# Transformer encoder block: two attention kinds, output projection, squared-ReLU MLP

A Trainium2 kernel in Tile, and a series of changes to it. Each change is traced through the code, then its result is given.

The kernel runs one encoder block over a 512-row sample batch `S_` and a 256-row prompt batch `P_`. Each operand of the projections, attention products and MLP is split into a high and a low F32R part, and `mm3` issues three matmuls per product into `acc` tiles in PSUM; ScalarE, VectorE and GpSimd do the evacuation, norms, rope and softmax. Python generators yield costs, `pace` interleaves attention with projections by those costs, and `defer` postpones transposes until a later `tick` or `flush`. Large SBUF tiles share the 28 slots of the `heap` tag, weights from `load_w` rotate through three `raw`, `whi` and `wlo` slots, and PSUM is divided into four `acc` and four `att` tiles. Tracked dependencies between accesses order the engines, and a slot passes on only after every access to its earlier tile.

## The inputs

The reference program's inputs, by name, type and shape:

~~~text
x_prompt: float32 [1, 256, 1024]
x_sample: float32 [1, 512, 1024]
norm_attn: float32 [1, 1024]
w_in: float32 [1, 1024, 2304]
q_norm_a: float32 [1, 64]
k_norm_a: float32 [1, 64]
q_norm_b: float32 [1, 64]
k_norm_b: float32 [1, 64]
sink_b: float32 [1, 8]
out_norm_a: float32 [1, 512]
out_norm_b: float32 [1, 512]
w_o: float32 [1, 1024, 1024]
norm_mlp: float32 [1, 1024]
w_up: float32 [1, 1024, 4096]
w_down: float32 [1, 4096, 1024]
~~~

## The kernel

This version passes the check below.

~~~python
from contextlib import ExitStack
import concourse.bass as bass
import concourse.tile as tile
from concourse import mybir
from concourse._compat import with_exitstack
from concourse.masks import make_identity
F32 = mybir.dt.float32
F32R = mybir.dt.float32r
AF = mybir.ActivationFunctionType
ALU = mybir.AluOpType
AX = mybir.AxisListType
P = 128
D = 1024
HD = 64
NF = 32
FC = 4
EPS = 1e-6
BIG = 1e30
NHEAP = 28
NW = 3
NPR = 4
LAT = 8.0
MM, TR = 0.216, 0.109
RATIO = 1.4, 1.4, 0.65, 1.1
NT2 = 4
@with_exitstack
def tile_encoder(ctx: ExitStack, tc: tile.TileContext, a):
    nc = tc.nc
    sb = ctx.enter_context(tc.tile_pool(name="sb", bufs=1))
    ps = ctx.enter_context(tc.tile_pool(name="ps", bufs=1, space=bass.MemoryType.PSUM))
    def heap(shape, dt, name):
        return sb.tile(shape, dt, tag="heap", name=name, bufs=NHEAP)
    def acc(name):
        return ps.tile([P, 512], F32, tag="acc", name=name, bufs=4)
    def att(name):
        return ps.tile([P, 512], F32, tag="att", name=name, bufs=4)
    ident = sb.tile([P, P], F32, name="ident")
    make_identity(nc, ident)
    mhalf = sb.tile([P, 8], F32, name="mhalf")
    nc.gpsimd.memset(mhalf, -0.5)
    rx = sb.tile([P, 6], F32, name="rx")
    ones = sb.tile([P, 1], F32, name="ones")
    nc.gpsimd.memset(ones, 1.0)
    gat = sb.tile([P, 8], F32, name="gat")
    nc.sync.dma_start(gat, a["gat"])
    def rsqrt_mean(out, ss, n, tmp):
        w = ss.shape[-1]
        nc.vector.tensor_scalar(tmp, ss, 1.0 / n, EPS, op0=ALU.mult, op1=ALU.add)
        nc.gpsimd.tensor_tensor(out, tmp, mhalf[:, :w], op=ALU.pow)
    clk = [0.0]
    later = []
    def tick(c):
        clk[0] += c
        while later and later[0][0] <= clk[0]:
            later.pop(0)[1]()
    def defer(dt, f):
        later.append((clk[0] + dt, f))
    def flush():
        while later:
            later.pop(0)[1]()
    def run(s):
        for c in s:
            tick(c)
    def pace(main, fill, ratio):
        f = 0.0
        for c in main:
            tick(c)
            f += c * ratio
            while f > 0:
                d = next(fill, 0)
                if not d:
                    break
                tick(d)
                f -= d
    def until(fill, done):
        while not done():
            c = next(fill)
            tick(c if c else 1.0)
    def split(raw, hi, lo):
        nc.scalar.activation(hi, raw, AF.Copy)
        nc.vector.tensor_sub(lo, raw, hi.bitcast(F32))
    def load_w(src, shape, name):
        with tc.high_priority(offset=600):
            raw = sb.tile(shape, F32, tag="raw", name=name + "r", bufs=3)
            hi = sb.tile(shape, F32R, tag="whi", name=name + "h", bufs=NW)
            lo = sb.tile(shape, F32R, tag="wlo", name=name + "l", bufs=NW)
            nc.sync.dma_start(raw, src)
            split(raw, hi, lo)
        return hi, lo
    def load_xT(b, u, nk, n):
        name = f"xT{b.nm}{u}"
        raw = sb.tile([P, nk, n], F32, tag="raw", name=name + "r", bufs=3)
        hi = heap([P, nk, n], F32R, name + "h")
        lo = heap([P, nk, n], F32R, name + "l")
        nc.sync.dma_start(raw, a["xT" + b.nm][u])
        for j in range(nk):
            k = u * nk + j
            g = gat[:, k:k + 1]
            nc.scalar.activation(hi[:, j], raw[:, j], AF.Copy, scale=g)
            nc.vector.scalar_tensor_tensor(lo[:, j], raw[:, j], g, hi[:, j].bitcast(F32),
                                           op0=ALU.mult, op1=ALU.subtract)
        if u == 0:
            b.xq = heap([P, nk, n], F32, name + "q")
            nc.scalar.activation(b.xq, raw, AF.Square)
        else:
            sq = heap([P, nk, n], F32, name + "q")
            nc.scalar.activation(sq, raw, AF.Square)
            nc.gpsimd.tensor_add(b.xq, b.xq, sq)
        return hi, lo
    def mm3(out, xh, xl, wh, wl, start, stop):
        nc.tensor.matmul(out, xh, wh, start=start, stop=False)
        nc.tensor.matmul(out, xh, wl, start=False, stop=False)
        nc.tensor.matmul(out, xl, wh, start=False, stop=stop)
    junk_n = [0]
    def junk(w=512):
        junk_n[0] += 1
        return sb.tile([P, w], F32, tag="t2", name=f"junk{junk_n[0]}", bufs=NT2)
    class Batch:
        def __init__(self):
            self.done = set()
    S_, P_ = Batch(), Batch()
    S_.n, S_.t0, S_.nt, S_.nm = 512, 0, 4, "s"
    P_.n, P_.t0, P_.nt, P_.nm = 256, 4, 2, "p"
    def load_x(b):
        b.xT = []
        per = 1024 // b.n
        for u in range(8 // per):
            b.xT.append(None)
    def xT_unit(b, u):
        per = 1024 // b.n
        b.xT[u] = load_xT(b, u, per, b.n)
    def xT_slice(b, k, t):
        per = 1024 // b.n
        h, l = b.xT[k // per]
        j = k % per
        return h[:, j, t * P:(t + 1) * P], l[:, j, t * P:(t + 1) * P]
    def x_stats(b):
        per = 1024 // b.n
        pt = att(f"xs{b.nm}")
        for t in range(b.nt):
            for j in range(per):
                nc.tensor.matmul(pt[:, t:t + 1], b.xq[:, j, t * P:(t + 1) * P], ones,
                                 start=(t == 0 and j == 0), stop=(t == b.nt - 1 and j == per - 1),
                                 skip_group_check=True)
        tmp = sb.tile([P, 4], F32, tag="sm", name=f"rxt{b.nm}", bufs=2)
        nc.vector.tensor_scalar(tmp[:, :b.nt], pt[:, :b.nt], 1.0 / D, EPS, op0=ALU.mult, op1=ALU.add)
        nc.gpsimd.tensor_tensor(rx[:, b.t0:b.t0 + b.nt], tmp[:, :b.nt], mhalf[:, :b.nt], op=ALU.pow)
    def project(b, c, width, evac, first=False):
        nk = 1024 // width
        per = 1024 // b.n
        pts = None
        for u in range(8 // nk):
            if first:
                for v in range(u * nk // per, ((u + 1) * nk - 1) // per + 1):
                    if b.xT[v] is None:
                        xT_unit(b, v)
            wh, wl = load_w(a[f"w_in{c}"][u], [P, nk, width], f"wi{b.nm}{c}_{u}")
            if pts is None:
                pts = [acc(f"pj{b.nm}{c}_{t}") for t in range(b.nt)]
            for t in range(b.nt):
                for j in range(nk):
                    k = u * nk + j
                    xh, xl = xT_slice(b, k, t)
                    mm3(pts[t][:, :width], xh, xl, wh[:, j], wl[:, j], k == 0, k == 7)
                yield 3 * nk * MM * width / 512
        if first and b is S_:
            tables()
        if first:
            x_stats(b)
        for t in range(b.nt):
            f = evac(t, pts[t])
            if f:
                defer(LAT + 2 * t, f)
        b.done.add(c)
    def head_norm(b, t, pt, nh, name):
        rxt = rx[:, b.t0 + t:b.t0 + t + 1]
        w = nh * HD
        qn = sb.tile([P, 8, HD], F32, tag="t2", name=name, bufs=NT2)
        q2 = qn.rearrange("p h d -> p (h d)")[:, :w]
        nc.scalar.activation(q2, pt[:, :w], AF.Copy)
        sq = junk()[:, :w]
        nc.scalar.activation(sq, q2, AF.Square, scale=rxt)
        sm = sb.tile([P, 3, 8], F32, tag="sm3", name=name + "s", bufs=4)
        nc.vector.reduce_sum(sm[:, 0, :nh], sq.rearrange("p (h d) -> p h d", d=HD), axis=AX.X)
        rsqrt_mean(sm[:, 2, :nh], sm[:, 0, :nh], HD, sm[:, 1, :nh])
        nc.gpsimd.tensor_scalar(sm[:, 0, :nh], sm[:, 2, :nh], rxt, None, op0=ALU.mult)
        nc.vector.tensor_mul(qn[:, :nh], qn[:, :nh],
                             sm[:, 0, :nh, None].to_broadcast([P, nh, HD]))
        return qn
    def rope(t, qn, parts, name):
        tmp = sb.tile([P, 2, 8, 16], F32, tag="rp", name=name, bufs=2)
        for h0, nh, g in parts:
            hs = slice(h0, h0 + nh)
            for i, tab in ((0, T1), (1, T2)):
                nc.gpsimd.tensor_tensor(tmp[:, i, hs], qn[:, hs, 0:16],
                                        tab[:, t, g, None, :].to_broadcast([P, nh, 16]), op=ALU.mult)
        h0, h1 = parts[0][0], parts[-1][0] + parts[-1][1]
        hs = slice(h0, h1)
        nc.gpsimd.tensor_sub(qn[:, hs, 0:8], tmp[:, 0, hs, 0:8], tmp[:, 1, hs, 8:16])
        nc.gpsimd.tensor_add(qn[:, hs, 8:16], tmp[:, 0, hs, 8:16], tmp[:, 1, hs, 0:8])
    def to_T(qn, npair, name):
        pt = att(name)
        for i in range(npair):
            nc.tensor.transpose(pt[:, i * P:(i + 1) * P],
                                qn[:, 2 * i:2 * i + 2].rearrange("p h d -> p (h d)"), ident)
        return pt
    def gained(hi, lo, src, g):
        nc.scalar.activation(hi, src, AF.Copy, scale=gv[:, g:g + 1])
        nc.vector.scalar_tensor_tensor(lo, src, gv[:, g:g + 1], hi.bitcast(F32),
                                       op0=ALU.mult, op1=ALU.subtract)
    def hilo(b, name):
        if b is P_:
            t = heap([P, 2, 2, b.n], F32R, name)
            return t[:, 0], t[:, 1]
        return [heap([P, 2, b.n], F32R, name + x) for x in "hl"]
    def evac_qkA(b, half):
        q = hilo(b, f"qA{b.nm}{half}")
        k = hilo(b, f"kA{b.nm}{half}")
        def evac(t, pt):
            qn = head_norm(b, t, pt, 8, f"qn{b.nm}{half}_{t}")
            rope(t, qn, ((0, 4, 0), (4, 4, 1)), f"rp{b.nm}{half}_{t}")
            def rest():
                pT = to_T(qn, 4, f"qT{b.nm}{half}_{t}").rearrange("p (i n) -> p i n", i=4)
                ts = slice(t * P, (t + 1) * P)
                gained(q[0][:, :, ts], q[1][:, :, ts], pT[:, 0:2], 0)
                gained(k[0][:, :, ts], k[1][:, :, ts], pT[:, 2:4], 1)
            return rest
        return q, k, evac
    def v_split(b, t, pt, vt):
        rxt = rx[:, b.t0 + t:b.t0 + t + 1]
        src = pt.rearrange("p (h d) -> p h d", d=HD)
        nc.scalar.activation(vt[:, :, 0], src, AF.Copy, scale=rxt)
        nc.vector.scalar_tensor_tensor(vt[:, :, 1], src, rxt, vt[:, :, 0].bitcast(F32),
                                       op0=ALU.mult, op1=ALU.subtract)
    def evac_v(b):
        v = []
        def evac(t, pt):
            v.append(heap([P, 8, 2, HD], F32R, f"vA{b.nm}{t}"))
            v_split(b, t, pt, v[t])
        return v, evac
    def evac_qB(b):
        q = [hilo(b, f"qB{b.nm}{i}") for i in range(2)]
        def evac(t, pt):
            qn = head_norm(b, t, pt, 8, f"qnB{b.nm}_{t}")
            rope(t, qn, ((0, 8, 2),), f"rpB{b.nm}_{t}")
            def rest():
                pT = to_T(qn, 4, f"qTB{b.nm}_{t}").rearrange("p (i n) -> p i n", i=4)
                ts = slice(t * P, (t + 1) * P)
                for i in range(2):
                    gained(q[i][0][:, :, ts], q[i][1][:, :, ts], pT[:, 2 * i:2 * i + 2], 2)
            return rest
        return q, evac
    def evac_kvB(b):
        kk = heap([P, 1024], F32R, f"kB{b.nm}")
        vv = kk[:, 512:] if b is P_ else heap([P, 1024], F32R, f"vB{b.nm}")
        k = (kk[:, 0:b.n], kk[:, b.n:2 * b.n])
        v = [vv[:, 256 * t:256 * t + 256].rearrange("p (h x d) -> p h x d", h=2, x=2) for t in range(b.nt)]
        def evac(t, pt):
            qn = head_norm(b, t, pt, 2, f"knB{b.nm}_{t}")
            rope(t, qn, ((0, 2, 3),), f"rkB{b.nm}_{t}")
            v_split(b, t, pt[:, P:2 * P], v[t])
            def rest():
                pT = to_T(qn, 1, f"kTB{b.nm}_{t}")
                ts = slice(t * P, (t + 1) * P)
                gained(k[0][:, ts], k[1][:, ts], pT[:, 0:P], 3)
            return rest
        return k, v, evac
    def attend(b, groups):
        small = b is P_
        steps = [(G, i) for G in groups for i in range(2)]
        state = {}
        def scores(G, i):
            nm, q, k, v, heads, g, kt, mask, col, sink = G
            qt = 2 * g + i
            k0, k1 = kt(qt)
            w = (k1 - k0) * P
            sc = [att(f"sc{nm}_{qt}{j}") for j in range(2)]
            for x, y in ((0, 0), (0, 1), (1, 0)):
                for j in range(2):
                    pr = slice(j * HD, (j + 1) * HD)
                    nc.tensor.matmul(sc[j][:, :w], q[x][pr, qt * P:(qt + 1) * P],
                                     k[y][pr, k0 * P:k1 * P], start=(x + y == 0), stop=(x == 1))
            tts = []
            for j in range(2):
                h = heads[j]
                tt = sb.tile([P, 512], F32, tag="prob", name=f"pr{nm}_{qt}{j}", bufs=NPR)
                nm_ap = NM[:, b.t0 + qt, h:h + 1]
                nc.vector.tensor_tensor_reduce(
                    tt[:, :w], sc[j][:, :w], mask(qt, k0, w), scale=1.0,
                    scalar=BIG if sink is None else sink[:, h - 8:h - 7],
                    op0=ALU.add, op1=ALU.min, accum_out=nm_ap)
                nc.scalar.activation(tt[:, :w], tt[:, :w], AF.Exp, bias=nm_ap, scale=-1.0,
                                     accum_out=LS[:, b.t0 + qt, h:h + 1])
                tts.append(tt)
            state[id(G), i] = tts
            return 6 * MM * w / 512
        def probs_T(G, i):
            nm, q, k, v, heads, g, kt, mask, col, sink = G
            qt = 2 * g + i
            k0, k1 = kt(qt)
            w = (k1 - k0) * P
            lo_k = min(kt(2 * g)[0], kt(2 * g + 1)[0])
            if i == 0:
                if small:
                    both = [heap([P, 2, 2, 256], F32R, f"PT{nm}_{g}{x}") for x in "hl"]
                    PT = [[x[:, j] for x in both] for j in range(2)]
                else:
                    both = None
                    PT = [[heap([P, 4, 256], F32R, f"PT{nm}_{g}{j}{x}") for x in "hl"] for j in range(2)]
                state[id(G)] = PT, both
            PT, both = state[id(G)]
            tts = state[id(G), i]
            qs = slice(i * P, (i + 1) * P)
            ks = slice(k0 - lo_k, k1 - lo_k)
            if small:
                pt = att(f"pt{nm}_{qt}")
                for j in range(2):
                    for kb in range(2):
                        nc.tensor.transpose(pt[:, (2 * j + kb) * P:(2 * j + kb + 1) * P],
                                            tts[j][:, kb * P:(kb + 1) * P], ident)
                src = pt.rearrange("p (i n) -> p i n", n=P)
                hi, lo = (x.rearrange("p j k q -> p (j k) q")[:, :, qs] for x in both)
                nc.scalar.activation(hi, src, AF.Copy)
                nc.vector.tensor_sub(lo, src, hi.bitcast(F32))
            else:
                for j in range(2):
                    pt = att(f"pt{nm}_{qt}{j}")
                    for n in range(k1 - k0):
                        nc.tensor.transpose(pt[:, n * P:(n + 1) * P], tts[j][:, n * P:(n + 1) * P], ident)
                    src = pt[:, :w].rearrange("p (i n) -> p i n", n=P)
                    nc.scalar.activation(PT[j][0][:, ks, qs], src, AF.Copy)
                    nc.vector.tensor_sub(PT[j][1][:, ks, qs], src, PT[j][0][:, ks, qs].bitcast(F32))
            return 2 * (k1 - k0) * TR
        def values(G):
            nm, q, k, v, heads, g, kt, mask, col, sink = G
            PT, _ = state[id(G)]
            lo_k = min(kt(2 * g)[0], kt(2 * g + 1)[0])
            hi_k = max(kt(2 * g)[1], kt(2 * g + 1)[1])
            po = att(f"po{nm}_{g}")
            first = True
            for j in range(2):
                for kb in range(lo_k, hi_k):
                    use = [i for i in range(2) if kt(2 * g + i)[0] <= kb < kt(2 * g + i)[1]]
                    q0, q1 = use[0] * P, (use[-1] + 1) * P
                    for x in range(2):
                        nc.tensor.matmul(po[:, 256 * j + q0:256 * j + q1], v(kb, j),
                                         PT[j][x][:, kb - lo_k, q0:q1], start=first,
                                         stop=(j == 1 and kb == hi_k - 1 and x == 1),
                                         skip_group_check=True)
                        first = False
            oT = sb.tile([P, 512], F32, tag="oT", name=f"oT{nm}_{g}", bufs=2)
            nc.scalar.activation(oT, po, AF.Copy)
            state[id(G), "o"] = oT
            return 4 * (hi_k - lo_k) * TR
        def outs(G):
            nm, q, k, v, heads, g, kt, mask, col, sink = G
            oT = state[id(G), "o"]
            pb = att(f"pb{nm}_{g}")
            for i in range(4):
                nc.tensor.transpose(pb[:, i * P:(i + 1) * P], oT[:, i * P:(i + 1) * P], ident)
            for j in range(2):
                hc = col(heads[j])
                nc.vector.reduce_sum(
                    b.o[heads[j] // 8][:, 2 * g:2 * g + 2, hc * HD:(hc + 1) * HD],
                    pb[:, 256 * j:256 * j + 256].rearrange("p (t x d) -> p t d x", t=2, x=2), axis=AX.X)
            return 4 * TR
        yield scores(*steps[0])
        for n, (G, i) in enumerate(steps):
            c = 0
            if n + 1 < len(steps):
                c += scores(*steps[n + 1])
                yield c
                c = 0
            c += probs_T(G, i)
            if i == 0 and n >= 2:
                c += values(steps[n - 1][0])
            if i == 1 and n >= 3:
                c += outs(steps[n - 2][0])
            yield c
        yield values(groups[-1])
        yield outs(groups[-1])
    def groups_A(b, half, q, k, v):
        for pr in range(2):
            h0 = 4 * half + 2 * pr
            for g in range(b.nt // 2):
                yield (f"{b.nm}A{h0}", (q[0][:, pr], q[1][:, pr]), (k[0][:, pr], k[1][:, pr]),
                       lambda kb, j, h0=h0: v[kb][:, h0 + j].rearrange("p x d -> p (x d)"),
                       (h0, h0 + 1), g, lambda qt: (0, b.nt),
                       lambda qt, k0, w: MA[:, 384 - P * qt:384 - P * qt + w], lambda h: h, None)
    def groups_B(b, q, k, v):
        for pr in range(4):
            qq = q[pr // 2]
            for g in range(b.nt // 2):
                yield (f"{b.nm}B{pr}", (qq[0][:, pr % 2], qq[1][:, pr % 2]), k,
                       lambda kb, j: v[kb][:, j].rearrange("p x d -> p (x d)"),
                       (8 + pr, 12 + pr), g, lambda qt: (max(0, qt - 1), min(b.nt, qt + 2)),
                       lambda qt, k0, w: MB[:, (k0 - qt + 1) * P:(k0 - qt + 1) * P + w],
                       lambda h: h - 8, nsink)
    def mix_norm(b, grp):
        ts = slice(b.t0, b.t0 + b.nt)
        hs = slice(8 * grp, 8 * grp + 8)
        if grp == 1:
            e = sb.tile([P, 4, 8], F32, tag="sink", name=f"e{b.nm}", bufs=1)
            nc.vector.tensor_sub(e[:, :b.nt], NM[:, ts, hs],
                                 nsink[:, None, :].to_broadcast([P, b.nt, 8]))
            nc.scalar.activation(e[:, :b.nt], e[:, :b.nt], AF.Exp)
            nc.vector.tensor_add(LS[:, ts, hs], LS[:, ts, hs], e[:, :b.nt])
        nc.vector.reciprocal(LS[:, ts, hs], LS[:, ts, hs])
        sm = sb.tile([P, 3, 4], F32, tag="smo", name=f"smo{b.nm}{grp}", bufs=2)
        for t in range(b.nt):
            o = b.o[grp][:, t]
            o3 = o.rearrange("p (h d) -> p h d", d=HD)
            nc.vector.tensor_mul(o3, o3, LS[:, b.t0 + t, hs, None].to_broadcast([P, 8, HD]))
            nc.scalar.activation(junk(), o, AF.Square, accum_out=sm[:, 0, t:t + 1])
            rsqrt_mean(sm[:, 2, t:t + 1], sm[:, 0, t:t + 1], 512, sm[:, 1, t:t + 1])
            nc.vector.scalar_tensor_tensor(o, o, sm[:, 2, t:t + 1], go[:, 512 * grp:512 * grp + 512],
                                           op0=ALU.mult, op1=ALU.mult)
    def mix_T(b, grp, t):
        o = b.o[grp][:, t]
        m = heap([P, 2, 4, P], F32R, f"mx{b.nm}{grp}{t}")
        b.mx[t, grp] = m
        pt = att(f"mx{b.nm}{grp}{t}")
        for i in range(4):
            nc.tensor.transpose(pt[:, i * P:(i + 1) * P], o[:, i * P:(i + 1) * P], ident)
        src = pt.rearrange("p (i n) -> p i n", n=P)
        nc.scalar.activation(m[:, 0], src, AF.Copy)
        nc.vector.tensor_sub(m[:, 1], src, m[:, 0].bitcast(F32))
    def out_proj(b):
        b.h = []
        for n in range(2):
            h = sb.tile([P, b.nt, 512], F32, tag="o" + b.nm, name=f"h{b.nm}{n}", bufs=2)
            nc.sync.dma_start(
                h, a["x"][b.t0 * P:(b.t0 + b.nt) * P, n * 512:(n + 1) * 512].rearrange("(t p) d -> p t d", p=P))
            b.h.append(h)
        for n in range(2):
            pts = None
            for u in range(4):
                wh, wl = load_w(a["w_o"][n, u], [P, 2, 512], f"wo{b.nm}{n}_{u}")
                if pts is None:
                    pts = [acc(f"wo{b.nm}{n}_{t}") for t in range(b.nt)]
                for t in range(b.nt):
                    for j in range(2):
                        k = 2 * u + j
                        m = b.mx[t, k // 4]
                        mm3(pts[t], m[:, 0, k % 4], m[:, 1, k % 4], wh[:, j], wl[:, j], k == 0, k == 7)
                    yield 6 * MM
            for t in range(b.nt):
                nc.vector.tensor_add(b.h[n][:, t], b.h[n][:, t], pts[t])
    def mlp_norm(b):
        per = 1024 // b.n
        b.hn = [[heap([P, per, b.n], F32R, f"hn{b.nm}{u}{x}") for x in "hl"] for u in range(8 // per)]
        sm = sb.tile([P, 4, 4], F32, tag="smh", name=f"smh{b.nm}", bufs=2)
        for t in range(b.nt):
            for n in range(2):
                nc.scalar.activation(junk(), b.h[n][:, t], AF.Square, accum_out=sm[:, n, t:t + 1])
            nc.gpsimd.tensor_add(sm[:, 2, t:t + 1], sm[:, 0, t:t + 1], sm[:, 1, t:t + 1])
            rsqrt_mean(sm[:, 2, t:t + 1], sm[:, 2, t:t + 1], D, sm[:, 3, t:t + 1])
            for n in range(2):
                hs = sb.tile([P, 512], F32, tag="t2", name=f"hs{b.nm}{t}{n}", bufs=NT2)
                nc.vector.scalar_tensor_tensor(hs, b.h[n][:, t], sm[:, 2, t:t + 1],
                                               gm[:, 512 * n:512 * n + 512], op0=ALU.mult, op1=ALU.mult)
                defer(LAT + t, lambda t=t, n=n, hs=hs: mlp_T(b, t, n, hs))
    def mlp_T(b, t, n, hs):
        per = 1024 // b.n
        ts = slice(t * P, (t + 1) * P)
        pt = att(f"hT{b.nm}{t}{n}")
        for i in range(4):
            nc.tensor.transpose(pt[:, i * P:(i + 1) * P], hs[:, i * P:(i + 1) * P], ident)
        for c in range(4 // per):
            src = pt[:, c * per * P:(c + 1) * per * P].rearrange("p (i n) -> p i n", n=P)
            hi, lo = b.hn[n * 4 // per + c]
            nc.scalar.activation(hi[:, :, ts], src, AF.Copy)
            nc.vector.tensor_sub(lo[:, :, ts], src, hi[:, :, ts].bitcast(F32))
    def up(b, f, w, u):
        per = 1024 // b.n
        wh, wl = w
        pt = acc(f"u{f}{b.nm}")
        o = pt[:, :b.n]
        for k in range(8):
            hi, lo = (x[:, k % per] for x in b.hn[k // per])
            nc.tensor.matmul(o, wh[:, k], hi, start=(k == 0), stop=False)
            nc.tensor.matmul(o, wh[:, k], lo, start=False, stop=False)
            nc.tensor.matmul(o, wl[:, k], hi, start=False, stop=(k == 7))
        r = sb.tile([P, 512], F32, tag="prob", name=f"r{f}{b.nm}", bufs=NPR)[:, :b.n]
        r2 = sb.tile([P, 512], F32, tag="t2", name=f"q{f}{b.nm}", bufs=NT2)[:, :b.n]
        nc.scalar.activation(r, o, AF.Relu)
        nc.scalar.activation(u[0], r, AF.Square)
        nc.vector.tensor_mul(r2, r, r)
        nc.vector.tensor_sub(u[1], r2, u[0].bitcast(F32))
        return 24 * MM * b.n / 512
    def chunk_tiles(c):
        us = [[heap([P, 2, 512], F32R, f"us{c}{i}{x}") for x in "hl"] for i in range(FC // 2)]
        up = [heap([P, FC, 256], F32R, f"up{c}{x}") for x in "hl"]
        return {S_: [[us[i // 2][x][:, i % 2] for x in range(2)] for i in range(FC)],
                P_: [[up[x][:, i] for x in range(2)] for i in range(FC)]}
    def mlp_up(c, u, bs, ws=None):
        for i in range(FC):
            f = c * FC + i
            w = ws[i] if ws else load_w(a["w_up"][f], [P, 8, P], f"wu{f}")
            for b in bs:
                yield up(b, f, w, u[b][i])
    def mlp_down(c, u):
        wd = [load_wd(c * FC + i) for i in range(FC)]
        for b in (S_, P_):
            for t in range(b.nt):
                ts = slice(t * P, (t + 1) * P)
                for n in range(2):
                    pt = acc(f"y{c}{b.nm}{t}{n}")
                    ns = slice(n * 512, (n + 1) * 512)
                    for i in range(FC):
                        uh, ul = (x[:, ts] for x in u[b][i])
                        mm3(pt, uh, ul, wd[i][0][:, ns], wd[i][1][:, ns], i == 0, i == FC - 1)
                    nc.vector.tensor_add(b.h[n][:, t], b.h[n][:, t], pt)
                    if c == NF // FC - 1:
                        nc.sync.dma_start(a["y" + b.nm][t * P:(t + 1) * P, ns], b.h[n][:, t])
                    yield 3 * FC * MM
    def load_wh(f):
        with tc.high_priority(offset=300):
            raw = sb.tile([P, 8, P], F32, tag="raw", name=f"wu{f}r", bufs=3)
            hi = heap([P, 8, P], F32R, f"wu{f}h")
            lo = heap([P, 8, P], F32R, f"wu{f}l")
            nc.sync.dma_start(raw, a["w_up"][f])
            split(raw, hi, lo)
        return hi, lo
    def load_wd(f):
        with tc.high_priority(offset=300):
            raw = sb.tile([P, D], F32, tag="raw", name=f"wd{f}r", bufs=3)
            hi = heap([P, D], F32R, f"wd{f}h")
            lo = heap([P, D], F32R, f"wd{f}l")
            nc.sync.dma_start(raw, a["w_down"][f * P:(f + 1) * P, :])
            split(raw, hi, lo)
        return hi, lo
    gv = sb.tile([P, 4], F32, name="gv")
    gb = sb.tile([P, 4, 16], F32, name="gb")
    cc = sb.tile([P, 2, 4, 16], F32, name="cc")
    T1 = sb.tile([P, 4, 4, 16], F32, name="T1")
    T2 = sb.tile([P, 4, 4, 16], F32, name="T2")
    MA = sb.tile([P, 896], F32, name="MA")
    MB = sb.tile([P, 384], F32, name="MB")
    nsink = sb.tile([P, 8], F32, name="nsink")
    NM = sb.tile([P, 6, 16], F32, name="NM")
    LS = sb.tile([P, 6, 16], F32, name="LS")
    def tables():
        for j in range(2):
            nc.sync.dma_start(gv[j * HD:(j + 1) * HD], a["gqk"].rearrange("g d -> d g"))
        for j in range(2):
            nc.gpsimd.memset(gv[j * HD:j * HD + 16], 1.0)
        for g in (0, 2):
            nc.vector.tensor_scalar(gv[:, g:g + 1], gv[:, g:g + 1], -(HD ** -0.5), None, op0=ALU.mult)
        nc.sync.dma_start(gb, a["gqk"][None, :, 0:16].to_broadcast([P, 4, 16]))
        nc.sync.dma_start(cc, a["rope"])
        for i, T in ((0, T1), (1, T2)):
            for t in range(4):
                nc.vector.tensor_mul(T[:, t], gb, cc[:, i, t, None, :].to_broadcast([P, 4, 16]))
        nc.sync.dma_start(MA, a["mA"])
        nc.sync.dma_start(MB, a["mB"])
        nc.sync.dma_start(nsink, a["sink"].to_broadcast([P, 8]))
        nc.vector.tensor_scalar(nsink, nsink, -1.0, None, op0=ALU.mult)
    def qkv(b):
        b.xT = [None] * (b.n * 8 // 1024)
        b.o = [sb.tile([P, b.nt, 512], F32, tag="o" + b.nm, name=f"o{b.nm}{i}", bufs=2) for i in range(2)]
        b.mx = {}
        q0, k0, ev0 = evac_qkA(b, 0)
        yield from project(b, 0, 512, ev0, first=True)
        b.vA, evv = evac_v(b)
        yield from project(b, 1, 512, evv)
        b.A0 = list(groups_A(b, 0, q0, k0, b.vA))
        q1, k1, ev1 = evac_qkA(b, 1)
        yield from project(b, 2, 512, ev1)
        b.A1 = list(groups_A(b, 1, q1, k1, b.vA))
        qB, evq = evac_qB(b)
        yield from project(b, 3, 512, evq)
        kB, vB, evk = evac_kvB(b)
        yield from project(b, 4, 256, evk)
        b.B = list(groups_B(b, qB, kB, vB))
    def wait():
        mark = later[-1] if later else None
        while mark is not None and mark in later:
            yield 0
    def fills():
        yield from qkv(S_)
        yield from qkv(P_)
    fill = fills()
    until(fill, lambda: 1 in S_.done)
    flush()
    pace(attend(S_, S_.A0), fill, RATIO[0])
    until(fill, lambda: 2 in S_.done)
    flush()
    pace(attend(S_, S_.A1), fill, RATIO[1])
    until(fill, lambda: 4 in S_.done)
    flush()
    go = heap([P, D], F32, "go")
    nc.sync.dma_start(go, a["go"].to_broadcast([P, D]))
    mix_norm(S_, 0)
    pace(attend(S_, S_.B), fill, RATIO[2])
    until(fill, lambda: 4 in P_.done)
    mix_norm(S_, 1)
    for grp in range(2):
        for t in range(4):
            defer(LAT * grp + 2 * t, lambda grp=grp, t=t: mix_T(S_, grp, t))
    gm = heap([P, D], F32, "gm")
    def fills2():
        yield from wait()
        yield from out_proj(S_)
        S_.done.add("o")
        nc.sync.dma_start(gm, a["gm"].to_broadcast([P, D]))
        mlp_norm(S_)
        yield from wait()
        yield from mlp_up(0, u0, (S_,), w0)
    fill = fills2()
    pace(attend(P_, P_.A0), fill, RATIO[3])
    pace(attend(P_, P_.A1), fill, RATIO[3])
    mix_norm(P_, 0)
    pace(attend(P_, P_.B), fill, RATIO[3])
    mix_norm(P_, 1)
    for grp in range(2):
        for t in range(2):
            defer(LAT * grp + 2 * t, lambda grp=grp, t=t: mix_T(P_, grp, t))
    w0 = [load_wh(f) for f in range(FC)]
    u0 = chunk_tiles(0)
    until(fill, lambda: "o" in S_.done and len(P_.mx) == 4)
    run(out_proj(P_))
    mlp_norm(P_)
    for c in fill:
        tick(c if c else 1.0)
    flush()
    run(mlp_up(0, u0, (P_,), w0))
    run(mlp_down(0, u0))
    for c in range(1, NF // FC):
        u = chunk_tiles(c)
        run(mlp_up(c, u, (S_, P_)))
        run(mlp_down(c, u))
def _layouts(x_prompt, x_sample, norm_attn, w_in, q_norm_a, k_norm_a, q_norm_b, k_norm_b,
             sink_b, out_norm_a, out_norm_b, w_o, norm_mlp, w_up, w_down):
    import numpy as np
    f = np.float32
    c = np.ascontiguousarray
    xs, xp = np.asarray(x_sample)[0], np.asarray(x_prompt)[0]
    w = np.asarray(w_in)[0]
    ar = {"x": np.concatenate([xs, xp], 0)}
    ar["xTs"] = c(xs.T.reshape(4, 2, P, 512).transpose(0, 2, 1, 3))
    ar["xTp"] = c(xp.T.reshape(2, 4, P, 256).transpose(0, 2, 1, 3))
    qa, ka, va = w[:, 0:512], w[:, 512:1024], w[:, 1024:1536]
    qb, kb, vb = w[:, 1536:2048], w[:, 2048:2176], w[:, 2176:2304]
    qb = qb.reshape(D, 2, 4, HD).transpose(0, 2, 1, 3).reshape(D, 512)
    cols = [np.concatenate([qa[:, :256], ka[:, :256]], 1), va,
            np.concatenate([qa[:, 256:], ka[:, 256:]], 1), qb]
    for i, m in enumerate(cols):
        ar[f"w_in{i}"] = c(m.reshape(4, 2, P, 512).transpose(0, 2, 1, 3))
    ar["w_in4"] = c(np.concatenate([kb, vb], 1).reshape(2, 4, P, 256).transpose(0, 2, 1, 3))
    ar["w_o"] = c(np.asarray(w_o)[0].reshape(4, 2, P, 2, 512).transpose(3, 0, 2, 1, 4))
    ar["w_up"] = c(np.asarray(w_up)[0].reshape(8, P, NF, P).transpose(2, 1, 0, 3))
    ar["w_down"] = c(np.asarray(w_down)[0])
    ar["gat"] = c(np.asarray(norm_attn)[0].reshape(8, P).T)
    ar["gqk"] = np.stack([np.asarray(g)[0] for g in (q_norm_a, k_norm_a, q_norm_b, k_norm_b)])
    ar["go"] = np.concatenate([np.asarray(out_norm_a)[0], np.asarray(out_norm_b)[0]])[None]
    ar["gm"] = np.asarray(norm_mlp)
    ar["sink"] = np.asarray(sink_b)
    inv = f(500000.0) ** (-np.arange(8, dtype=f) * f(2.0) / f(16))
    ang = np.arange(512, dtype=f)[:, None] * inv[None, :]
    cs = np.stack([np.cos(ang), np.sin(ang)]).astype(f)
    ar["rope"] = c(np.concatenate([cs, cs], -1).reshape(2, 4, P, 16).transpose(2, 0, 1, 3))
    d = np.arange(896)[None, :] - 384 - np.arange(P)[:, None]
    ad = np.abs(d)
    n = (ad <= 64) + 1 * ((d % 4 == 0) & (ad <= 256)) + 1 * (d % 16 == 0)
    ar["mA"] = np.where(n > 0, -np.log(np.maximum(n, 1)), BIG).astype(f)
    d = np.arange(384)[None, :] - P - np.arange(P)[:, None]
    ar["mB"] = np.where(np.abs(d) <= 128, 0.0, BIG).astype(f)
    return ar
def kernel(**inputs):
    import numpy as np
    import concourse.bacc as bacc
    from concourse.bass_utils import run_bass_kernel_spmd
    nc = bacc.Bacc("TRN2", target_bir_lowering=False, num_devices=1)
    arrays = _layouts(**inputs)
    aps = {n: nc.dram_tensor(n, v.shape, mybir.dt.from_np(v.dtype), kind="ExternalInput").ap()
           for n, v in arrays.items()}
    for n, s in (("yp", 256), ("ys", 512)):
        aps[n] = nc.dram_tensor(n, (s, D), F32, kind="ExternalOutput").ap()
    with tile.TileContext(nc) as tc:
        tile_encoder(tc, aps)
    r = run_bass_kernel_spmd(nc, [arrays], core_ids=[0])
    return tuple(r.results[0][n][None] for n in ("yp", "ys"))
~~~

## The check

Each version is built for the chip and then run in the instruction-level simulator with its race detector on. The run must end, and the outputs must be finite and agree with the reference within bounds. A version can fail by a data race (a PSUM bank conflict among them), a semaphore race, a deadlock, NaN or inf, wrong values, a read of memory that it has not written, or a refusal by the build. The simulator fills memory that was never written with NaN and refuses most reads of bytes that still belong to an earlier tile. Tile gives a tile its slot at its first write; tiles of one tag take their slots in the order in which the code first writes them, while other ready work may be reordered; a deadlock over slots is found when the kernel is built.

## Change 1, to the kernel above

~~~diff
--- before.py
+++ after.py
@@ -20,6 +20,7 @@
 NW = 3
 NPR = 4
 LAT = 8.0
+RD = 0
 MM, TR = 0.216, 0.109
 RATIO = 1.4, 1.4, 0.65, 1.1
 NT2 = 4
@@ -42,7 +43,8 @@
     ones = sb.tile([P, 1], F32, name="ones")
     nc.gpsimd.memset(ones, 1.0)
     gat = sb.tile([P, 8], F32, name="gat")
-    nc.sync.dma_start(gat, a["gat"])
+    with tc.high_priority(offset=600):
+        nc.sync.dma_start(gat, a["gat"])
     def rsqrt_mean(out, ss, n, tmp):
         w = ss.shape[-1]
         nc.vector.tensor_scalar(tmp, ss, 1.0 / n, EPS, op0=ALU.mult, op1=ALU.add)
@@ -183,21 +185,17 @@
         sm = sb.tile([P, 3, 8], F32, tag="sm3", name=name + "s", bufs=4)
         nc.vector.reduce_sum(sm[:, 0, :nh], sq.rearrange("p (h d) -> p h d", d=HD), axis=AX.X)
         rsqrt_mean(sm[:, 2, :nh], sm[:, 0, :nh], HD, sm[:, 1, :nh])
-        nc.gpsimd.tensor_scalar(sm[:, 0, :nh], sm[:, 2, :nh], rxt, None, op0=ALU.mult)
-        nc.vector.tensor_mul(qn[:, :nh], qn[:, :nh],
-                             sm[:, 0, :nh, None].to_broadcast([P, nh, HD]))
+        nc.vector.scalar_tensor_tensor(qn[:, :nh], qn[:, :nh], rxt,
+                                       sm[:, 2, :nh, None].to_broadcast([P, nh, HD]),
+                                       op0=ALU.mult, op1=ALU.mult)
         return qn
-    def rope(t, qn, parts, name):
+    def rope(t, qn, nh, g, name):
         tmp = sb.tile([P, 2, 8, 16], F32, tag="rp", name=name, bufs=2)
-        for h0, nh, g in parts:
-            hs = slice(h0, h0 + nh)
-            for i, tab in ((0, T1), (1, T2)):
-                nc.gpsimd.tensor_tensor(tmp[:, i, hs], qn[:, hs, 0:16],
-                                        tab[:, t, g, None, :].to_broadcast([P, nh, 16]), op=ALU.mult)
-        h0, h1 = parts[0][0], parts[-1][0] + parts[-1][1]
-        hs = slice(h0, h1)
-        nc.gpsimd.tensor_sub(qn[:, hs, 0:8], tmp[:, 0, hs, 0:8], tmp[:, 1, hs, 8:16])
-        nc.gpsimd.tensor_add(qn[:, hs, 8:16], tmp[:, 0, hs, 8:16], tmp[:, 1, hs, 0:8])
+        for i, tab in ((0, T1), (1, T2)):
+            tb = tab[:, t, 0:8] if g == 0 else tab[:, t, 7 + g, None, :].to_broadcast([P, nh, 16])
+            (nc.vector if RD & 1 else nc.gpsimd).tensor_tensor(tmp[:, i, :nh], qn[:, :nh, 0:16], tb, op=ALU.mult)
+        (nc.vector if RD & 2 else nc.gpsimd).tensor_sub(qn[:, :nh, 0:8], tmp[:, 0, :nh, 0:8], tmp[:, 1, :nh, 8:16])
+        (nc.vector if RD & 2 else nc.gpsimd).tensor_add(qn[:, :nh, 8:16], tmp[:, 0, :nh, 8:16], tmp[:, 1, :nh, 0:8])
     def to_T(qn, npair, name):
         pt = att(name)
         for i in range(npair):
@@ -218,7 +216,7 @@
         k = hilo(b, f"kA{b.nm}{half}")
         def evac(t, pt):
             qn = head_norm(b, t, pt, 8, f"qn{b.nm}{half}_{t}")
-            rope(t, qn, ((0, 4, 0), (4, 4, 1)), f"rp{b.nm}{half}_{t}")
+            rope(t, qn, 8, 0, f"rp{b.nm}{half}_{t}")
             def rest():
                 pT = to_T(qn, 4, f"qT{b.nm}{half}_{t}").rearrange("p (i n) -> p i n", i=4)
                 ts = slice(t * P, (t + 1) * P)
@@ -242,7 +240,7 @@
         q = [hilo(b, f"qB{b.nm}{i}") for i in range(2)]
         def evac(t, pt):
             qn = head_norm(b, t, pt, 8, f"qnB{b.nm}_{t}")
-            rope(t, qn, ((0, 8, 2),), f"rpB{b.nm}_{t}")
+            rope(t, qn, 8, 1, f"rpB{b.nm}_{t}")
             def rest():
                 pT = to_T(qn, 4, f"qTB{b.nm}_{t}").rearrange("p (i n) -> p i n", i=4)
                 ts = slice(t * P, (t + 1) * P)
@@ -257,7 +255,7 @@
         v = [vv[:, 256 * t:256 * t + 256].rearrange("p (h x d) -> p h x d", h=2, x=2) for t in range(b.nt)]
         def evac(t, pt):
             qn = head_norm(b, t, pt, 2, f"knB{b.nm}_{t}")
-            rope(t, qn, ((0, 2, 3),), f"rkB{b.nm}_{t}")
+            rope(t, qn, 2, 2, f"rkB{b.nm}_{t}")
             v_split(b, t, pt[:, P:2 * P], v[t])
             def rest():
                 pT = to_T(qn, 1, f"kTB{b.nm}_{t}")
@@ -531,10 +529,10 @@
             split(raw, hi, lo)
         return hi, lo
     gv = sb.tile([P, 4], F32, name="gv")
-    gb = sb.tile([P, 4, 16], F32, name="gb")
+    gb = sb.tile([P, 10, 16], F32, name="gb")
     cc = sb.tile([P, 2, 4, 16], F32, name="cc")
-    T1 = sb.tile([P, 4, 4, 16], F32, name="T1")
-    T2 = sb.tile([P, 4, 4, 16], F32, name="T2")
+    T1 = sb.tile([P, 4, 10, 16], F32, name="T1")
+    T2 = sb.tile([P, 4, 10, 16], F32, name="T2")
     MA = sb.tile([P, 896], F32, name="MA")
     MB = sb.tile([P, 384], F32, name="MB")
     nsink = sb.tile([P, 8], F32, name="nsink")
@@ -547,11 +545,12 @@
             nc.gpsimd.memset(gv[j * HD:j * HD + 16], 1.0)
         for g in (0, 2):
             nc.vector.tensor_scalar(gv[:, g:g + 1], gv[:, g:g + 1], -(HD ** -0.5), None, op0=ALU.mult)
-        nc.sync.dma_start(gb, a["gqk"][None, :, 0:16].to_broadcast([P, 4, 16]))
+        for g, h0, nh in ((0, 0, 4), (1, 4, 4), (2, 8, 1), (3, 9, 1)):
+            nc.sync.dma_start(gb[:, h0:h0 + nh], a["gqk"][g:g + 1, None, 0:16].to_broadcast([P, nh, 16]))
         nc.sync.dma_start(cc, a["rope"])
         for i, T in ((0, T1), (1, T2)):
             for t in range(4):
-                nc.vector.tensor_mul(T[:, t], gb, cc[:, i, t, None, :].to_broadcast([P, 4, 16]))
+                nc.vector.tensor_mul(T[:, t], gb, cc[:, i, t, None, :].to_broadcast([P, 10, 16]))
         nc.sync.dma_start(MA, a["mA"])
         nc.sync.dma_start(MB, a["mB"])
         nc.sync.dma_start(nsink, a["sink"].to_broadcast([P, 8]))
~~~

The change folds the `rxt` multiply of `head_norm` into one `scalar_tensor_tensor`, expands `gb`, `T1` and `T2` to ten rows per position for a single-pass `rope`, and raises the priority of the `gat` load. Two things are to be checked: whether each row that `rope` selects carries the gain of its head, and whether `qn` is scaled exactly once by `rxt` and by `sm[:, 2]`.

`tables` fills `gb` from `((0, 0, 4), (1, 4, 4), (2, 8, 1), (3, 9, 1))`: rows 0 to 3 hold gain 0, rows 4 to 7 gain 1, row 8 gain 2 and row 9 gain 3, in the order of `gqk`. `T1[:, t]` and `T2[:, t]` cover all ten rows. `_layouts` puts four q heads before four k heads in `w_in0` and `w_in2`, and g = 0 takes `tab[:, t, 0:8]`. For g = 1 and 2, `7 + g` is row 8 for the B queries and row 9 for the B keys. Each head meets its own gain, and `project` calls `tables()` before any `evac`.

In `head_norm` the Copy leaves `qn` unscaled, and `scale=rxt` in the Square reaches only `sq`. `sm[:, 2, :nh]` is the inverse root of the mean of those squares plus `EPS`. The `scalar_tensor_tensor` forms `qn` times `rxt` times `sm[:, 2]`, and the GpSimd product that folded `rxt` into `sm[:, 0]` is gone, so each factor enters once. `gat` has a slot of its own, and its readers wait for the load at any priority.

Verdict: it passes the check.

Result: the version passed the check.

## Change 2, on top of change 1

~~~diff
--- before.py
+++ after.py
@@ -43,8 +43,7 @@
     ones = sb.tile([P, 1], F32, name="ones")
     nc.gpsimd.memset(ones, 1.0)
     gat = sb.tile([P, 8], F32, name="gat")
-    with tc.high_priority(offset=600):
-        nc.sync.dma_start(gat, a["gat"])
+    nc.sync.dma_start(gat, a["gat"])
     def rsqrt_mean(out, ss, n, tmp):
         w = ss.shape[-1]
         nc.vector.tensor_scalar(tmp, ss, 1.0 / n, EPS, op0=ALU.mult, op1=ALU.add)
@@ -91,10 +90,11 @@
         return hi, lo
     def load_xT(b, u, nk, n):
         name = f"xT{b.nm}{u}"
-        raw = sb.tile([P, nk, n], F32, tag="raw", name=name + "r", bufs=3)
+        raw = heap([P, nk, n], F32, name + "r")
         hi = heap([P, nk, n], F32R, name + "h")
         lo = heap([P, nk, n], F32R, name + "l")
-        nc.sync.dma_start(raw, a["xT" + b.nm][u])
+        with tc.high_priority(offset=600):
+            nc.sync.dma_start(raw, a["xT" + b.nm][u])
         for j in range(nk):
             k = u * nk + j
             g = gat[:, k:k + 1]
~~~

The change takes `raw` in `load_xT` from the heap instead of the `raw` tag, raises the priority of its load, and returns the `gat` load to ordinary priority. Two things are to be checked: whether the `NHEAP` slots can serve every heap tile in first-write order with `raw` added, and whether the early load into `raw` waits for its slot's previous readers.

`raw` is `[P, nk, n]` with 1024 floats per partition, the size of a heap slot. Each unit writes four heap tiles: `raw`, `hi`, `lo` and `xq` or `sq`. The q and k tiles are written only in deferred `rest` functions, so the four units of `S_` are the first sixteen heap writes, and 28 slots take them without a release.

The units of `P_` load during `S_.A1`, after the last projection of `S_` has used its `xT` tiles. There the fill runs only while `attend` stands at a yield, where at most one group's four `PT` tiles remain. At the second unit the heap holds those 4, `vA` 4, q and k of A1 4, the B tiles 6, the first unit's `hi`, `lo` and `xq` 3, and four new ones: 25 of 28.

`high_priority` advances a DMA among ready work and removes no dependency. The loads for `S_` enter slots without an earlier tile. A load for `P_` that enters a used slot depends on every access to its former tile, so it follows all those readers.

Verdict: it passes the check.

Result: the version passed the check.

## Change 3, to the kernel above

~~~diff
--- before.py
+++ after.py
@@ -163,8 +163,6 @@
                     xh, xl = xT_slice(b, k, t)
                     mm3(pts[t][:, :width], xh, xl, wh[:, j], wl[:, j], k == 0, k == 7)
                 yield 3 * nk * MM * width / 512
-        if first and b is S_:
-            tables()
         if first:
             x_stats(b)
         for t in range(b.nt):
@@ -184,7 +182,8 @@
         nc.vector.reduce_sum(sm[:, 0, :nh], sq.rearrange("p (h d) -> p h d", d=HD), axis=AX.X)
         rsqrt_mean(sm[:, 2, :nh], sm[:, 0, :nh], HD, sm[:, 1, :nh])
         nc.gpsimd.tensor_scalar(sm[:, 0, :nh], sm[:, 2, :nh], rxt, None, op0=ALU.mult)
-        nc.vector.tensor_mul(qn[:, :nh], qn[:, :nh],
+        qn = sb.tile([P, 8, HD], F32, tag="t2", name=name, bufs=NT2)
+        nc.vector.tensor_mul(qn[:, :nh], pt[:, :w].rearrange("p (h d) -> p h d", d=HD),
                              sm[:, 0, :nh, None].to_broadcast([P, nh, HD]))
         return qn
     def rope(t, qn, parts, name):
@@ -562,6 +561,8 @@
         b.mx = {}
         q0, k0, ev0 = evac_qkA(b, 0)
         yield from project(b, 0, 512, ev0, first=True)
+        if b is S_:
+            tables()
         b.vA, evv = evac_v(b)
         yield from project(b, 1, 512, evv)
         b.A0 = list(groups_A(b, 0, q0, k0, b.vA))
~~~

The change moves `tables()` from inside `project` to after the first projection in `qkv`, and makes `head_norm` write its scaled result from `pt` into a second `t2` tile. Two things are to be checked: whether `T1` and `T2` are written before the `rope` calls that read them, and whether `NT2` slots suffice for three `t2` tiles per `head_norm` call.

`project` ends with `f = evac(t, pts[t])` for four values of t, and `yield from project(b, 0, 512, ev0, first=True)` returns only after that loop. `evac` in `evac_qkA` calls `rope` at once; only `rest` is deferred. `rope` starts with the pair `(0, T1)` and multiplies `qn[:, hs, 0:16]` by `tab[:, t, g, None, :]`. The only writer of `T1` and `T2` is the `tensor_mul` in `tables()`, which the code now reaches after all four calls. The reads come first in the code, so the tracked dependency makes the write wait for them, not the reverse.

At t = 3, three scaled `qn` tiles and the fourth copy fill `NT2` = 4 slots, and `sq` waits. The transposes of t = 0 free one slot; they need only their `qn`, `ident` and an `att` tile, so the slots suffice.

The break is in the first projection of `S_`: for t = 0, GpSimd reads `T1[:, 0]` before anything has written it.

Verdict: it reads memory that it has not written, or goes out of bounds.

Result: the version read memory that it had not written, or went out of bounds.

~~~text
RuntimeError: Attempt to read data for sbuf tensor T1_76 (id: 14) accessed memory that's uninitialized
~~~

## Change 4, to the kernel above

~~~diff
--- before.py
+++ after.py
@@ -618,7 +618,12 @@
             defer(LAT * grp + 2 * t, lambda grp=grp, t=t: mix_T(P_, grp, t))
     w0 = [load_wh(f) for f in range(FC)]
     u0 = chunk_tiles(0)
-    until(fill, lambda: "o" in S_.done and len(P_.mx) == 4)
+    n = 0
+    for c in fill:
+        tick(c if c else 1.0)
+        n += c
+        if c and not later:
+            break
     run(out_proj(P_))
     mlp_norm(P_)
     for c in fill:
~~~

The change replaces the `until` condition before `out_proj(P_)` with a loop that stops at the first nonzero cost from `fill` at which `later` is empty. Two things are to be checked: whether all four entries of `P_.mx` exist when `out_proj(P_)` starts, and whether any part of `out_proj(S_)` still unissued then can obtain its `acc`, `whi` and `wlo` slots.

The four `mix_T` calls for `P_` are deferred by 0, 2, 8 and 10. Each `yield 6 * MM` of `out_proj(S_)` advances the clock by 1.296, so the eighth tick reaches 10.368 and runs the last call. The loop breaks there, and `P_.mx` has all four entries.

`P_.A0` and `P_.A1` together cost 13.904, and the `wait()` in front of `out_proj(S_)` ends at 14, so it starts in `P_.B`. That attention costs 13.904; times 1.1 it draws twelve yields, and the loop adds eight. Sixteen of the twenty finish n = 0, and four are `u` = 0 of n = 1. The four `acc` tiles of n = 1 have seen only k = 0 and 1, and hold all four slots.

`run(out_proj(P_))` needs two `acc` slots. Its weights for `u` = 0, 1 and 2 keep the three `whi` slots, since their matmuls write those missing tiles, and `u` = 3 waits. The weights `S_` still needs are first written behind it. `S_` waits for `whi`, `whi` for the `acc` tiles of `P_`, and these for `S_`: a closed circle.

Verdict: it deadlocks.

Result: the version deadlocked.

~~~text
DeadlockException: Deadlock detected!
Tile wop0_0_3975 (needed by I-3977, InstMatmult from kernel.py::111) is waiting for a slot of tag 'acc' of pool 'ps' (bufs=4); all of that tag's slots are held by wos1_0_3921, wos1_1_3922, wos1_2_3923, wos1_3_3924.
Tile wop0_3h_4026 (needed by I-4029, InstActivation from kernel.py::80) is waiting for a slot of tag 'whi' of pool 'sb' (bufs=3); all of that tag's slots are held by wop0_0h_3970, wop0_1h_3990, wop0_2h_4008.
Tile wop1_2r_4083 (needed by I-4086, InstDMACopy from kernel.py::87) is waiting for a slot of tag 'raw' of pool 'sb' (bufs=3); all of that tag's slots are held by wop0_3r_4025, wop1_0r_4045, wop1_1r_4065.
If the tiles on a line above must be live at the same time, raise bufs= for their tag or give some of them another tag.
  line 685, in kernel: with tile.TileContext(nc) as tc:
~~~

## Change 5, to the kernel above

~~~diff
--- before.py
+++ after.py
@@ -175,16 +175,14 @@
     def head_norm(b, t, pt, nh, name):
         rxt = rx[:, b.t0 + t:b.t0 + t + 1]
         w = nh * HD
-        qn = sb.tile([P, 8, HD], F32, tag="t2", name=name, bufs=NT2)
-        q2 = qn.rearrange("p h d -> p (h d)")[:, :w]
-        nc.scalar.activation(q2, pt[:, :w], AF.Copy)
         sq = junk()[:, :w]
-        nc.scalar.activation(sq, q2, AF.Square, scale=rxt)
+        nc.scalar.activation(sq, pt[:, :w], AF.Square, scale=rxt)
         sm = sb.tile([P, 3, 8], F32, tag="sm3", name=name + "s", bufs=4)
         nc.vector.reduce_sum(sm[:, 0, :nh], sq.rearrange("p (h d) -> p h d", d=HD), axis=AX.X)
         rsqrt_mean(sm[:, 2, :nh], sm[:, 0, :nh], HD, sm[:, 1, :nh])
         nc.gpsimd.tensor_scalar(sm[:, 0, :nh], sm[:, 2, :nh], rxt, None, op0=ALU.mult)
-        nc.vector.tensor_mul(qn[:, :nh], qn[:, :nh],
+        qn = sb.tile([P, 8, HD], F32, tag="t2", name=name, bufs=NT2)
+        nc.vector.tensor_mul(qn[:, :nh], pt[:, :w].rearrange("p (h d) -> p h d", d=HD),
                              sm[:, 0, :nh, None].to_broadcast([P, nh, HD]))
         return qn
     def rope(t, qn, parts, name):
@@ -562,6 +560,8 @@
         b.mx = {}
         q0, k0, ev0 = evac_qkA(b, 0)
         yield from project(b, 0, 512, ev0, first=True)
+        if b is S_:
+            tables()
         b.vA, evv = evac_v(b)
         yield from project(b, 1, 512, evv)
         b.A0 = list(groups_A(b, 0, q0, k0, b.vA))
~~~

The change makes `head_norm` square and scale directly from `pt`, allocating `qn` at the final multiply, and adds a second `tables()` call after the first projection of `S_`. Two things are to be checked: whether rerunning `tables()` leaves `gv`, `T1`, `T2` and `nsink` correct for every reader, and whether `pt` keeps its `acc` slot until the multiply without a circular wait over `t2`.

The second `tables()` rebuilds everything from its source. The two DMAs rewrite all 128 partitions of `gv` before the memsets to 1.0 and the single multiply by `-(HD ** -0.5)`; `nsink` is reloaded before its multiply by -1.0; `gb` and `cc` are reloaded with the same data, so `T1` and `T2` get the same products. The `rope` reads of the first projection follow the first call, and the second call's writes wait for them. No `tick` lies between those `evac` calls and the second call, so every `rest` reads `gv` after it. All readers see correct tables.

`head_norm` now takes two `t2` tiles, `sq` and then `qn`. At t = 3 of the first projection, three older `qn` tiles and `sq` use `NT2` = 4 slots. `reduce_sum` is the last reader of `sq` and precedes the multiply, so `qn` takes that slot. The multiply is an access of `pt`, so the `acc` slot stays until then. Older `qn` tiles leave through transposes that need `ident` and an `att` tile, never an `acc` slot, so no circle arises.

Verdict: it passes the check.

Result: the version passed the check.

## Change 6, on top of change 5

~~~diff
--- before.py
+++ after.py
@@ -163,8 +163,6 @@
                     xh, xl = xT_slice(b, k, t)
                     mm3(pts[t][:, :width], xh, xl, wh[:, j], wl[:, j], k == 0, k == 7)
                 yield 3 * nk * MM * width / 512
-        if first and b is S_:
-            tables()
         if first:
             x_stats(b)
         for t in range(b.nt):
@@ -602,7 +600,6 @@
     def fills2():
         yield from wait()
         yield from out_proj(S_)
-        S_.done.add("o")
         nc.sync.dma_start(gm, a["gm"].to_broadcast([P, D]))
         mlp_norm(S_)
         yield from wait()
@@ -618,7 +615,12 @@
             defer(LAT * grp + 2 * t, lambda grp=grp, t=t: mix_T(P_, grp, t))
     w0 = [load_wh(f) for f in range(FC)]
     u0 = chunk_tiles(0)
-    until(fill, lambda: "o" in S_.done and len(P_.mx) == 4)
+    n = 0
+    for c in fill:
+        tick(c if c else 1.0)
+        n += c
+        if c and not later:
+            break
     run(out_proj(P_))
     mlp_norm(P_)
     for c in fill:
~~~

The change drops the `tables()` call inside `project`, keeping the one in `qkv`, and replaces the `until` before `out_proj(P_)` with a loop that stops once `later` is empty after a nonzero cost. Two things are to be checked: whether `T1` and `T2` are written before `rope` reads them, and whether unissued work of `out_proj(S_)` can still obtain its `acc`, `whi` and `wlo` slots.

`project` makes its four `evac` calls, each with a `rope` that reads `T1`, before `yield from` returns to the `tables()` call in `qkv`. `T1` is thus read unwritten, which is a fault of execution. A deadlock over slots is found while the kernel is built, so the second place is met first.

`out_proj(S_)` yields sixteen times per n, at 1.296 each. It starts in `P_.B`, since `P_.A0` and `P_.A1` cost 13.904 and its `wait()` lasts to 14. `P_.B` draws twelve yields, as 13.904 times 1.1 is 15.294. The deferred `mix_T` calls, up to 10, empty `later` after eight more. At twenty, n = 1 has only `u` = 0 traced, and its four `acc` tiles hold all four slots.

`out_proj(P_)` needs `acc` for its first matmul. Its first three weight pairs keep the three `whi` and `wlo` slots until those matmuls run, and its fourth waits. The weights for `u` = 1 to 3 of `S_` are first written behind it. `acc` waits for `S_`, `S_` for `whi`, and `whi` for `acc`.

Verdict: it deadlocks.

Result: the version deadlocked.

~~~text
DeadlockException: Deadlock detected!
Tile wop0_0_3951 (needed by I-3953, InstMatmult from kernel.py::111) is waiting for a slot of tag 'acc' of pool 'ps' (bufs=4); all of that tag's slots are held by wos1_0_3897, wos1_1_3898, wos1_2_3899, wos1_3_3900.
Tile wop0_3h_4002 (needed by I-4005, InstActivation from kernel.py::80) is waiting for a slot of tag 'whi' of pool 'sb' (bufs=3); all of that tag's slots are held by wop0_0h_3946, wop0_1h_3966, wop0_2h_3984.
Tile wop1_2r_4059 (needed by I-4062, InstDMACopy from kernel.py::87) is waiting for a slot of tag 'raw' of pool 'sb' (bufs=3); all of that tag's slots are held by wop0_3r_4001, wop1_0r_4021, wop1_1r_4041.
If the tiles on a line above must be live at the same time, raise bufs= for their tag or give some of them another tag.
  line 682, in kernel: with tile.TileContext(nc) as tc:
~~~

## Change 7, to the kernel above

~~~diff
--- before.py
+++ after.py
@@ -184,7 +184,8 @@
         nc.vector.reduce_sum(sm[:, 0, :nh], sq.rearrange("p (h d) -> p h d", d=HD), axis=AX.X)
         rsqrt_mean(sm[:, 2, :nh], sm[:, 0, :nh], HD, sm[:, 1, :nh])
         nc.gpsimd.tensor_scalar(sm[:, 0, :nh], sm[:, 2, :nh], rxt, None, op0=ALU.mult)
-        nc.vector.tensor_mul(qn[:, :nh], qn[:, :nh],
+        qn = sb.tile([P, 8, HD], F32, tag="t2", name=name, bufs=NT2)
+        nc.vector.tensor_mul(qn[:, :nh], pt[:, :w].rearrange("p (h d) -> p h d", d=HD),
                              sm[:, 0, :nh, None].to_broadcast([P, nh, HD]))
         return qn
     def rope(t, qn, parts, name):
~~~

The change gives the final multiply in `head_norm` a new `t2` tile as output and reads `pt` there instead of the copied `qn`. Two things are to be checked: whether `NT2` slots can serve three `t2` tiles per call while `qn` tiles await their deferred transposes, and whether `pt` still holds the projection when the multiply reads it.

A call now first writes three `t2` tiles: the copy, `sq` and the new `qn`. The copy's last reader is the Square, and the last reader of `sq` is `reduce_sum`, so only the new `qn` survives the call. In the first projection at t = 3, three such tiles and the copy hold the `NT2` = 4 slots and `sq` waits. The deferred `rest` of t = 0 frees one: its transposes read a finished `qn` and `ident` and write an `att` tile, where only the tile of `x_stats` comes earlier. Nothing there needs t = 3. Once `sq` is written the copy is spent, and `qn` takes its slot.

`pt` is an `acc` tile written by the projection's matmuls and only read afterwards. The multiply is one of its accesses, so the next projection's tile gets the slot after it. That later tile's matmuls wait, while the transposes that free `t2` need no `acc` slot. `sm` is the multiply's only other tensor input and lies in SBUF, which meets the limit of one PSUM input that the Trainium skill gives under "PSUM — Partial Sum Buffer".

Verdict: it passes the check.

Result: the version passed the check.
